# A change to a kernel

A Trainium2 kernel in raw Bass. Each change is traced through the code before it is run; then its result is given, and at the end why.

## The inputs

From the reference program:

~~~python
D_MODEL = 1024
BATCH = 1
SEQ = 256
DEPTH = 2
D_MIX = D_MODEL
HG_HEADS = 4
HG_DK = 64
HG_DV = 64
HG_QK = HG_HEADS * HG_DK
HG_W = HG_HEADS * HG_DV
GD_HEADS = 4
GD_DK = 128
GD_DV = 128
GD_QK = GD_HEADS * GD_DK
GD_W = GD_HEADS * GD_DV
RG_W = D_MIX - HG_W - GD_W
RG_BLOCKS = 4
RG_BD = RG_W // RG_BLOCKS
RG_C = 8.0
CONV_W = 4
D_FF = 2816
CHUNK = 64
EPS = 1e-6
SPLIT_SIZES = (HG_QK, HG_QK, HG_W, HG_W, GD_QK, GD_QK, GD_W, GD_W, GD_HEADS, GD_HEADS, RG_W, RG_W)
SPLIT_POINTS = tuple(int(p) for p in np.cumsum(SPLIT_SIZES)[:-1])
N_IN = int(sum(SPLIT_SIZES))
DEPTH_2 = 1
PLE_DIM = 256
RET_HEADS = 4
RET_QK_DIM = 256
RET_V_DIM = 512
RET_CHUNK = 128
RET_ROPE_BASE = 10000.0
DIL_GROUPS = ((128, 1), (512, 4), (2048, 16))
DIL_SLOTS = 8
DIL_HEAD_DIM = 64
DIL_BLOCK = 128
ROPE_THETA = 500000.0
ROPE_DIM = DIL_HEAD_DIM // 4
D_FF_2 = 4 * D_MODEL
RET_QK_W = RET_HEADS * RET_QK_DIM
RET_V_W = RET_HEADS * RET_V_DIM
DIL_HEADS = len(DIL_GROUPS) * DIL_SLOTS
def setup_inputs(seed=0):
    out = dict(first_inputs(seed))
    for name, value in second_inputs(seed + 1).items():
        if name != "x":
            out[name + "_2"] = value
    return out
def setup_inputs(seed=0):
    import zlib
    import numpy as np
    out = dict(_drawn_inputs(seed))
    spreads = {}
    factors = {'hg_norm_w': 4.696,
     'gd_norm_w': 3.373,
     'rg_br': 6.645,
     'rg_bi': 4.56,
     'norm_ffn2': 3.65,
     'b_gate_2': 8.0,
     'g_post_mix_2': 4.082,
     'g_pre_mlp_2': 12.963,
     'g_post_mlp_2': 19.656,
     'g_pre_ple_2': 33.549,
     'b_ple_gate_2': 64.0,
     'g_post_ple_2': 25.806}
    for name, (base, spread) in spreads.items():
        noise = np.random.default_rng([zlib.crc32(name.encode()), seed]).standard_normal(out[name].shape)
        drawn = base * np.exp(spread * noise) if base else spread * noise
        out[name] = jnp.asarray(drawn.astype(out[name].dtype))
    for name, factor in factors.items():
        out[name] = (out[name] * factor).astype(out[name].dtype)
    return out
~~~

## The kernel

This version passes the check below. Parts that the changes do not touch are left out, as marked.

~~~python
from contextlib import ExitStack
import numpy as np
import concourse.bass as bass
from concourse import mybir
ALU = mybir.AluOpType
ACT = mybir.ActivationFunctionType
AX = mybir.AxisListType
F32 = mybir.dt.float32
F32R = mybir.dt.float32r
I32 = mybir.dt.int32
P = 128
T = 256
NT = T // P
D = 1024
KD = D // P
DEPTH = 2
D_FF = 2816
PC = 256
PANEL = KD * PC
EPS = 1e-6
LEVELS = [64, 32, 16, 8, 4, 2, 1]
HG_H, HG_D = 4, 64
GD_H, GD_D = 4, 128
HP = P // 2
GATES0 = 4 * 256 + 4 * 512
RGX0 = GATES0 + 2 * GD_H
RET_H, RET_QK, RET_V = 4, 256, 512
# ... lines 28 to 34 stand in the diff
        ("g_post_ple_2", 8), ("b_gate_2", 16), ("b_ple_gate_2", 8), ("hg_lb", 4), ("hg_norm_w", 2),
        ("gd_norm_w", 2), ("gd_conv_w", 96), ("rg_conv_w", 16), ("rg_conv_b", 4), ("rg_br", 4),
# ... lines 37 to 89 left out
def build(nc, ap, out, stop_at=None):
    ctx = ExitStack()
    with ctx:
        def sb(name, shape, dt=F32):
            return ctx.enter_context(nc.sbuf_tensor(name, shape, dt))
        sems = {}
        def sem(name):
            if name not in sems:
                sems[name] = ctx.enter_context(nc.semaphore(name))
            return sems[name]
        raw = sb("raw", [P, RAW_SLOTS, PANEL])
        w_hi = sb("w_hi", [P, SPLIT_SLOTS, PANEL], F32R)
        w_lo = sb("w_lo", [P, SPLIT_SLOTS, PANEL], F32R)
# ... lines 103 to 107 left out
        u32 = sb("u32", [P, KD, T])
# ... lines 109 to 116 left out
        small = sb("small", [P, 160])
        bias = sb("bias", [P, 2])
        one_row = sb("one_row", [P, P])
        p32 = sb("p32", [P, 2, T])
        arena = sb("arena", [P, 17450])
        acc = ctx.enter_context(nc.psum_tensor("acc", [P, KD * T], F32))
        colb = ctx.enter_context(nc.psum_tensor("colb", [P, 3, 2 * T], F32))
        aux = ctx.enter_context(nc.psum_tensor("aux", [P, 2 * T], F32))
        bank = [acc[:, 512 * i:512 * i + 512] for i in range(4)]
        tail_c = {}
        def tail(l):
            return [colb[:, (tail_c[l] + i) % 3, :] for i in (2, 0, 1)] + [aux[:, :]]
        def c(name, i=0, n=1, rows=P):
            o = COL_AT[name] + i
            return cols[0:rows, o:o + n]
# ... lines 132 to 136 left out
        def view(at, *shape):
            n = int(np.prod(shape))
            v = arena[:, at:at + n]
            if len(shape) == 2:
                v = v.rearrange("p (a b) -> p a b", b=shape[1])
            if len(shape) == 3:
                v = v.rearrange("p (a b c) -> p a b c", b=shape[1], c=shape[2])
            return v
# ... lines 145 to 152 left out
        lt, sc = view(A0, 2, 4 * P), view(A0 + 1024, 2, 4 * P)
# ... lines 154 to 156 left out
        eq, xt, xx = view(A1, 4, P), view(A1 + 512, 2, 4 * P), view(A1 + 1536, 2, 2, 4 * HP)
        yl, rbeta = view(A1 + 2560, 2, 4 * HP), view(A1 + 2560, 4, T)
        dt_, vn = view(A1 + 3584, 2, 4 * P), view(A1 + 3584, 2, 4 * P)
        rr, vs = view(A1 + 1536, 4, P), view(A1 + 2048, 4, P)
        st, tmp = view(A1 + 2560, 4, P), view(A1 + 3072, 4, P)
        grs = lt.rearrange("p a (b t) -> p (a b) t", t=T)
        A2 = A1 + 4608
        hf, hq, hgate = view(A2, 2, T), view(A2 + 512, 2, T), view(A2 + 1024, 2, T)
# ... lines 165 to 171 stand in the diff
        rt, rrcp, rsq = view(A3 + 1536, 2, T), view(A3 + 2048, 2, T), view(A3 + 2560, 2, T)
# ... lines 173 to 175 left out
        hg_scores = [colb[:, 0, :], colb[:, 1, :], colb[:, 2, :], aux[:, :]]
# ... lines 177 to 183 stand in the diff
        halves = [slice(0, HP), slice(HP, P)]
# ... lines 185 to 219 left out
        schedule, panels, ops = [], [], []
# ... lines 221 to 227 left out
        def panel(src, kt, ncols, kind, xop, ready, **more):
            nonlocal n_col, n_act, n_dve, n_row
            r = dict(p=len(panels), src=src, kt=kt, nc=ncols, kind=kind, xop=xop, ready=ready, **more)
            if kind != "row" and early[0]:
                n_scaled[0] += 1
                r.update(xop=g_op(early[1]["ops"]), ready=[], gained=count["fill"] if early[0] == EARLY else None, scaled=n_scaled[0],
                         norm=count["norm"], fill=early[1], half=EARLY - early[0])
                early[0] -= 1
                fresh[0] = True
            elif kind != "row":
                r["fresh"], fresh[0] = fresh[0], False
            if kind != "row":
                r["c"] = n_col
                n_col += 1
                if r["by"] == "act":
                    n_act += 1
                    r["n"] = n_act
                else:
                    n_dve += 1
                    r["n"] = n_dve
                bank_users.append((r["by"], r["n"]))
            else:
                n_row += 1
            panels.append(r)
            schedule.append(("panel", r))
            return r
# ... lines 254 to 279 left out
        def step(name, **more):
            schedule.append((name, dict(panel=len(panels), nx=count["x"], op=len(ops), **more)))
        def g_op(n_ops):
            def get(kk):
                return tuple(gained_chunk(t, n_ops, kk // 2)[:, kk % 2, :] for t in (op_hi, op_lo))
# ... lines 285 to 313 left out
        def op_tiles(r):
            def get(kk):
                s = r["r"] % OP_SLOTS
                return op_hi[:, s, T * kk:T * kk + T], op_lo[:, s, T * kk:T * kk + T]
# ... lines 318 to 324 stand in the diff
                get = op_tiles(r)
            else:
                ready = base[0]
# ... lines 328 to 336 stand in the diff
            todo = None
            for i in range(n):
                g = panel(kpn(gate)[:, :, i * PC:(i + 1) * PC], KD, PC, "A", u_op, [("u_ready", 4 * f)],
                          by="act", evac=("silu_h", len(ops)))
# ... lines 341 to 354 left out
            row_gemm_panel(down, n - 1, todo, n == 1, True)
            x_update("half")
        def mixer(l):
# ... lines 358 to 365 stand in the diff
                step("op_lo", r=r)
                return r
# ... lines 368 to 382 left out
            cp(2560, PC, "A", ("silu", z[:, 0:2, :]))
# ... lines 384 to 404 stand in the diff
                for half in range(2):
# ... lines 406 to 408 left out
                    if half == 0:
# ... lines 410 to 429 stand in the diff
            if stop_at == "ffn1":
# ... lines 431 to 445 left out
            def cp(c0, kind, evac):
                return panel(w[:, :, c0:c0 + PC], KD, PC, kind, u_op, ready, by="act", evac=evac)["n"]
# ... lines 448 to 565 left out
        for i, (what, r) in enumerate(schedule):
# ... lines 567 to 569 left out
        def split_view(t, r):
            return t[:, r["p"] % SPLIT_SLOTS, 0:r["kt"] * r["nc"]]
# ... lines 572 to 578 left out
                eng.wait_ge(sem("panel_used"), r["panel"])
# ... lines 580 to 617 left out
                        sp.wait_ge(sem("w_lo_ready"), p - RAW_SLOTS + 1)
# ... lines 619 to 624 left out
        def _(pool):
            chain = [0]
            tt, ts = pool.tensor_tensor, pool.tensor_scalar
            def link(ins):
                chain[0] += 1
                ins.then_inc(sem("pool_chain"), 1)
                pool.wait_ge(sem("pool_chain"), chain[0])
# ... lines 632 to 640 left out
                pool.wait_ge(sem("rg_rcp"), l + 1)
# ... lines 642 to 660 left out
                pool.wait_ge(sem("act_evac"), r["evac"])
# ... lines 662 to 687 left out
            for what, r in schedule:
                if what in run:
                    run[what](r)
        @block.tensor
# ... lines 692 to 697 stand in the diff
                for name, v in r["ready"]:
                    if name not in late:
                        pe.wait_ge(sem(name), v)
                ready = dict(r["ready"])
                u_ready, op_ready = ready.get("u_ready"), ready.get("op_ready")
# ... lines 703 to 705 left out
                wh = split_view(w_hi, r).rearrange("p (k n) -> p k n", k=r["kt"])
                wl = split_view(w_lo, r).rearrange("p (k n) -> p k n", k=r["kt"])
                if r["kind"] == "row" and r["last"]:
                    pe.wait_ge(sem("w_lo_ready"), p + 1)
                    if op_ready:
                        pe.wait_ge(sem("op_ready"), op_ready)
                    for b in range(4):
                        for kk in range(r["kt"]):
                            xh, xl = r["xop"](kk)
                            for m in (2 * b, 2 * b + 1):
# ... lines 716 to 718 left out
                                last = mm(o, wl[:, kk, m_], xh, False, kk == r["kt"] - 1)
                        if b < 3:
                            last.then_inc(sem("acc_bank"), 1)
# ... lines 722 to 737 stand in the diff
                    for i, o in enumerate([colb[:, (r["c"] + i) % 3, :] for i in range(3)] + [aux[:, :]]):
# ... lines 739 to 742 left out
                        for m in range(2):
                            for kk in range(2):
                                xh, xl = r["xop"](kk)
# ... lines 746 to 750 left out
                elif r["kind"] == "W":
                    for ms in ((0, 1),) if r["half"] == 0 else ((0,), (1,)):
                        for part in range(3):
                            if part == 2:
                                pe.wait_ge(sem("w_lo_ready"), p + 1)
# ... lines 756 to 769 left out
                            pe.wait_ge(sem("w_lo_ready"), p + 1)
# ... lines 771 to 783 left out
                last.then_inc(sem("panel_used"), 1)
# ... lines 785 to 810 left out
                last.then_inc(sem("gd_ss"), 1)
# ... lines 812 to 821 left out
                last.then_inc(sem("rg_gates"), 1)
# ... lines 823 to 831 left out
            def gd_scores(r):
# ... lines 833 to 840 left out
                last.then_inc(sem("gd_scores"), 1)
            def gd_x0(r):
                l = r["l"]
                for j in range(NT):
                    pe.wait_ge(sem("gd_x"), 2 * l + j + 1)
                    for h in range(GD_H):
                        for b in halves:
                            at = slice(HP * h, HP * h + HP)
                            last = mm(bank[j][b, at], xx[b, j, 1, at], ident[b, b])
                    last.then_inc(sem("gd_x0"), 1)
            def gd_y(r):
# ... lines 852 to 857 stand in the diff
                            for b in halves:
                                last = mm(bank[2 + j][b, at], ltc[b, j, at], xx[b, j, 0, at])
                        else:
                            last = mm(bank[2 + j][halves[1], at], lto[halves[0], j, at], xx[halves[0], j, 0, at])
                    last.then_inc(sem("gd_y"), 1)
            def gd_z(r):
# ... lines 864 to 880 left out
                    last.then_inc(sem("gd_z"), 1)
# ... lines 882 to 884 left out
                    pe.wait_ge(sem("act_evac"), r["evac"])
# ... lines 886 to 908 left out
            def hg_out(r):
# ... lines 910 to 920 left out
                for n in range(3):
                    if n:
                        pe.wait_ge(sem("gd_tok"), 3 * l + n)
                    else:
                        pe.wait_ge(sem("gd_solved"), 2 * l + 2)
                    for h in range(GD_H):
# ... lines 927 to 932 stand in the diff
                def new_values(j, b):
                    pe.wait_ge(sem("gd_r"), 2 * l + j + 1)
                    for h in range(GD_H):
                        last = mm(tail(l)[b][:, hs[h]], xt[:, j, hs[h]], rr[:, h, :])
                    last.then_inc(sem("gd_vn"), 1)
                new_values(0, 2)
                pe.wait_ge(sem("hg_sq"), l + 1)
                mm(tail(l)[1], head_ones, sq[:, 0:2, :].rearrange("p a b -> p (a b)")).then_inc(sem("hg_sum"), 1)
                pe.wait_ge(sem("gd_vs"), l + 1)
                for h in range(GD_H):
                    last = mm(tail(l)[0][:, hs[h]], ktok[:, h, :], vs[:, h, :])
                last.then_inc(sem("gd_state"), 1)
                pe.wait_ge(sem("gd_state_copied"), l + 1)
                for h in range(GD_H):
# ... lines 947 to 958 stand in the diff
# ... lines 959 to 963 left out
            def ret_scores(r):
                h = r["h"]
                if h == 0:
                    pe.wait_ge(sem("roped"), 2)
                    pe.wait_ge(sem("act_evac"), r["evac"])
# ... lines 969 to 1004 left out
                pe.wait_ge(sem("act_evac"), r["evac"])
# ... lines 1006 to 1067 left out
        def _(act):
            chain = [0]
            def link(ins):
                chain[0] += 1
                ins.then_inc(sem("act_chain"), 1)
                act.wait_ge(sem("act_chain"), chain[0])
# ... lines 1074 to 1077 left out
                    act.wait_ge(sem("panel_used"), p - SPLIT_SLOTS + 1)
# ... lines 1079 to 1081 left out
            def split_hi_to(p):
                while n_hi[0] <= min(p, n_panels - 1):
                    split_hi(panels[n_hi[0]])
                    n_hi[0] += 1
# ... lines 1086 to 1100 left out
                        act.wait_ge(sem("panel_used"), r["p"] + 1)
# ... lines 1102 to 1116 left out
                            act.wait_ge(sem("panel_used"), r["p"] + 1)
# ... lines 1118 to 1125 left out
                    act.wait_ge(sem("panel_used"), r["p"] + 1)
# ... lines 1127 to 1148 left out
                ins.then_inc(sem("act_evac"), 1)
            def ln_exp_tables():
                act.preload_act_table_set("natural_log_exp_and_others")
# ... lines 1152 to 1164 left out
                        act.wait_ge(sem("panel_used"), r["panel"])
# ... lines 1166 to 1215 left out
                    act.wait_ge(sem("panel_used"), ops[r["r"] - OP_SLOTS]["panel"] + 1)
# ... lines 1217 to 1233 left out
                act.wait_ge(sem("gd_conv"), 2 * (6 * l + i + 1))
# ... lines 1235 to 1239 left out
            def gd_ss(r):
                l = r["l"]
                ln_exp_tables()
                act.wait_ge(sem("gd_ss"), l + 1)
                flat = sq[:, :, :].rearrange("p a b -> p (a b)")
                act.activation(flat, acc[:, :], ACT.Ln, bias=bias_eps).then_inc(sem("gd_ss_read"), 1)
                act.wait_ge(sem("gd_ss_read"), l + 1)
                act.activation(flat[:, 0:1024], flat[:, 0:1024], ACT.Exp, scale=-0.5, bias=bias_lndk)
                act.activation(flat[:, 1024:2048], flat[:, 1024:2048], ACT.Exp, scale=-0.5).then_inc(sem("gd_rn"), 1)
            def rg_gates(r):
                l = r["l"]
                act.wait_ge(sem("rg_gates"), l + 1)
                for g in range(2):
                    for t in range(2):
                        ins = act.activation(r_ig[:, 2 * g + t, :], bank[g][:, T * t:T * t + T], ACT.Sigmoid,
                                             bias=c(("rg_br", "rg_bi")[g], 2 * l + t))
                ins.then_inc(sem("rg_gates_read"), 1)
                act.wait_ge(sem("rg_gates_read"), l + 1)
# ... lines 1258 to 1281 stand in the diff
                act.activation(de[:, n % 4, :], de[:, n % 4, :], ACT.Exp).then_inc(sem("hg_e"), 1)
            def gd_reset(l, j):
                yl4 = yl[:, j, :].rearrange("p (h t) -> p h t", t=HP)
                act.activation(yl4, bc(k("half_ident", 0, HP), 1, 4), ACT.Copy).then_inc(sem("gd_reset"), 1)
            def gd_x0(r):
                l = r["l"]
                for j in range(NT):
                    act.wait_ge(sem("gd_x0"), 2 * l + j + 1)
                    act.activation(xx[:, j, 0, :], bank[j][:, 0:4 * HP], ACT.Copy).then_inc(sem("gd_xx"), 1)
                for j in range(NT):
                    gd_reset(l, j)
            def gd_y(r):
                l, i = r["l"], r["i"]
                if i == 6:
                    b = halves[1]
                    for j in range(NT):
                        act.wait_ge(sem("gd_y"), 12 * l + 10 + j + 1)
# ... lines 1299 to 1302 left out
                    act.wait_ge(sem("gd_z"), 12 * l + 2 * (i - 1) + j + 1)
# ... lines 1304 to 1325 left out
                    act.wait_ge(sem("gd_turned"), 3 * l + n + 1)
                    dst = vtok[:, n, :] if n < 2 else ktok.rearrange("p a b -> p (a b)")
                    act.activation(dst, aux[:, :], ACT.Copy).then_inc(sem("gd_tok"), 1)
# ... lines 1329 to 1344 left out
                        .then_inc(sem("gd_orstd"), 1)
# ... lines 1346 to 1356 left out
                    act.wait_ge(sem("op_ready"), r["op"] - 2)
# ... lines 1358 to 1373 left out
            def dil(r):
                def weights(a):
                    act.wait_ge(sem("dil_max"), a + 1)
                    d = ds_[a % 4]
                    for j in range(NT):
                        at, n = (0, 3 * P) if j == 0 else (3 * P, 6 * P)
                        ins = act.activation(d[:, at:at + n], d[:, at:at + n], ACT.Exp,
                                             bias=dneg[:, 2 * a + j:2 * a + j + 1],
# ... lines 1382 to 1389 left out
                for p in range(DIL_S // 2):
                    weights(2 * p)
                    weights(2 * p + 1)
                    turned(2 * p)
# ... lines 1394 to 1404 stand in the diff
        @block.vector
        def _(dve):
            chain = [0]
            def link(ins):
                chain[0] += 1
                ins.then_inc(sem("dve_chain"), 1)
                dve.wait_ge(sem("dve_chain"), chain[0])
            normed = [0]
            tt, ts, stt = dve.tensor_tensor, dve.tensor_scalar, dve.scalar_tensor_tensor
            def split_lo(r):
                p = r["p"]
                dve.wait_ge(sem("w_hi_ready"), p + 1)
                tt(split_view(w_lo, r), raw[:, p % RAW_SLOTS, 0:r["kt"] * r["nc"]],
                   split_view(w_hi, r).bitcast(F32), ALU.subtract).then_inc(sem("w_lo_ready"), 1)
            n_lo = [0]
            def split_lo_to(p):
                while n_lo[0] <= min(p, n_panels - 1) and not panels[n_lo[0]].get("gained"):
# ... lines 1422 to 1428 stand in the diff
                if r["kind"] in ("row", "W", "P"):
                    return
                src = colb[:, r["c"] % 3, :]
                if r.get("scaled"):
                    dve.wait_ge(sem("rstd_ready"), r["norm"])
                if r.get("scaled") or r["by"] == "dve":
                    dve.wait_ge(sem("panel_used"), r["p"] + 1)
                if r.get("scaled"):
                    s = src[:, 0:T * max(r["nc"] // P, 1)].rearrange("p (a t) -> p a t", t=T)
                    tt(s, s, bc(rstd[:, :], 1, r["nc"] // P), ALU.mult).then_inc(sem("scaled"), 1)
                    split_lo_to(r["p"] + 2)
                if r["by"] != "dve":
                    return
                if r.get("scaled"):
                    dve.wait_ge(sem("scaled"), r["scaled"])
                what = r["evac"]
                if what[0] == "h":
                    n = what[1]
                    dve.wait_ge(sem("act_evac"), what[2])
                    if n >= 2:
                        dve.wait_ge(sem("op_hi_ready"), n - 1)
                        dve.wait_ge(sem("op_ready"), n - 1)
                    tt(hid[:, n % 2, :], act_t[:, n % 2, :], src, ALU.mult).then_inc(sem("dve_evac"), 1)
                else:
                    dve.tensor_copy(what[1], src[0:what[3], 0:T]).then_inc(sem("dve_evac"), 1)
                    dve.wait_ge(sem("dve_evac"), r["n"])
            def relu2(r):
                dve.wait_ge(sem("act_evac"), r["evac"])
                n = r["r"]
                dve.wait_ge(sem("op_hi_ready"), n - 1)
                dve.wait_ge(sem("op_ready"), n - 1)
# ... lines 1460 to 1467 left out
                tt(op_lo[:, s, :], src, op_hi[:, s, :].bitcast(F32), ALU.subtract).then_inc(sem("op_ready"), 1)
# ... lines 1469 to 1490 left out
                dve.wait_ge(sem("panel_used"), r["panel"])
# ... lines 1492 to 1603 left out
            def rg_conv(r):
                l = r["l"]
                dve.wait_ge(sem("act_evac"), r["evac"])
                conv("rg_xc", xc, rg_in, lambda tap, t: c("rg_conv_w", 8 * l + 2 * tap + t), range(4), lambda t: c("rg_conv_b", 2 * l + t))
            def gd_conv(r):
                l, i = r["l"], r["i"]
                dve.wait_ge(sem("act_evac"), r["evac"])
                conv("gd_conv", qkv[:, 2 * i:2 * i + 2, :], gd_in[:, 2 * i:2 * i + 2, :],
                     lambda tap, t: c("gd_conv_w", 48 * l + 12 * tap + 2 * i + t), range(3))
            def gd_ss(r):
                l = r["l"]
# ... lines 1615 to 1625 stand in the diff
                for t in range(2):
# ... lines 1627 to 1633 stand in the diff
                dve.wait_ge(sem("gd_qk"), l + 1)
                link(tt(eq, qkv[:, 0:4, P:T], eq, ALU.mult))
                dve.tensor_copy(dlast, dt_[:, 0, :].rearrange("p (h t) -> p h t", t=P)[:, :, P - 1])
                dve.wait_ge(sem("gd_scores"), l + 1)
                for j in range(NT):
                    link(tt(lt[:, j, :], bank[j], dt_[:, j, :], ALU.mult))
                    rb = rbeta[:, :, P * j:P * j + P]
# ... lines 1641 to 1654 stand in the diff
                    if i < 6:
                        dve.wait_ge(sem("gd_y"), 12 * l + 2 * (i - 1) + j + 1)
                        dve.wait_ge(sem("gd_reset"), 10 * l + 2 * (i - 1) + j + 1)
# ... lines 1658 to 1678 stand in the diff
                l, i = r["l"], r["n"]
# ... lines 1680 to 1686 left out
                tt(dv[:, :, 0, :], mid, cv[:, :, 0, :], ALU.subtract).then_inc(sem("hg_de"), 1)
            def hg_products(l, i):
                n = ([P] + LEVELS)[i]
                dve.wait_ge(sem("hg_e"), 8 * l + i + 1)
                dv = de[:, i % 4, :].rearrange("p (b two n) -> p b two n", two=2, n=n)
                tt(dv[:, :, 1, :], dv[:, :, 1, :], by_block(hq, n)[:, :, 1, :], ALU.mult)
                tt(dv[:, :, 0, :], dv[:, :, 0, :], by_block(hk, n)[:, :, 0, :], ALU.mult).then_inc(sem("hg_qk"), 1)
            def hg_collect(l, n):
# ... lines 1695 to 1706 left out
                if n == 8:
                    link(ins)
                    v = [t[halves[1]].rearrange("p a b t -> p (a b) t") for t in (hat, hatc)]
                    ins = dve.tensor_copy(v[0][:, :, HP:P], v[1])
                ins.then_inc(sem("hg_copied"), 1)
# ... lines 1712 to 1719 stand in the diff
                    hg_collect(l, n - 1)
            def hg_out(r):
                l = r["l"]
                hg_collect(l, 8)
# ... lines 1724 to 1761 stand in the diff
                    dve.wait_ge(sem("dec_loaded"), 16)
# ... lines 1763 to 1771 left out
            def ya_(r):
                dve.wait_ge(sem("panel_used"), r["panel"])
                dve.tensor_copy(ya.rearrange("p a b -> p (a b)"), acc[:, :]).then_inc(sem("ya_ready"), 1)
# ... lines 1775 to 1778 left out
                dve.wait_ge(sem("act_evac"), r["evac"])
# ... lines 1780 to 1832 left out
                dve.wait_ge(sem("act_evac"), r["evac"])
# ... lines 1834 to 1836 left out
                dve.wait_ge(sem("panel_used"), r["panel"])
# ... lines 1838 to 1840 left out
            def mixed(r):
                i = r["i"]
                s = slice(2 * i, 2 * i + 2)
                dve.wait_ge(sem("act_evac"), r["evac"])
# ... lines 1845 to 1847 left out
                if i < 2:
                    dve.wait_ge(sem("op_hi_ready"), r["dil_op"])
                    dve.wait_ge(sem("op_ready"), r["dil_op"])
                tt(u32[:, s, :], yb[:, s, :], ya[:, s, :], ALU.add).then_inc(sem("mixed_ready"), 1)
            def ple(r):
                dve.wait_ge(sem("act_evac"), r["evac"])
                for b in range(4):
                    g = gate_t[:, 2 * b:2 * b + 2, :].rearrange("p a b -> p (a b)")
                    tt(g, g, ple_e[:, 2 * b:2 * b + 2, :].rearrange("p a b -> p (a b)"), ALU.mult)\
# ... lines 1857 to 1863 stand in the diff
                   "ple": ple, "relu2": relu2, "setup": setup, "setup_rest": setup_rest, "gate_rcp": gate_rcp,
# ... lines 1865 to 1867 left out
            dve.memset(one_row[:, :], 1.0).then_inc(sem("ones_set"), 1)
# ... lines 1869 to 1913 left out
~~~

## The check

Each version is built for the chip and then run in the instruction-level simulator with its race detector on. The run must end, and the outputs must be finite and agree with the reference within bounds. A version can fail by a data race, a semaphore race, a deadlock, NaN or inf, wrong values, a read of memory that it has not written, or a refusal by the build. The simulator fills memory that was never written with NaN and refuses most reads of bytes that still belong to an earlier tile.

## Change 1, to the kernel above

~~~diff
--- before.py
+++ after.py
@@ -28,7 +28,7 @@
 DIL_G, DIL_S, DIL_D = 3, 8, 64
 DIL_HALF = DIL_D // 4 // 2
 RAW_SLOTS, SPLIT_SLOTS, OP_SLOTS = 3, 2, 4
-AHEAD = ("gd_ss", "spread", "rg_scan", "hg_prep")
+AHEAD = ("gd_ss", "spread")
 EARLY = 2
 COLS = [("norm_ffn1", 16), ("norm_mix", 16), ("norm_ffn2", 16), ("norm_final", 8), ("g_pre_mix_2", 8),
         ("g_post_mix_2", 8), ("g_pre_mlp_2", 8), ("g_post_mlp_2", 8), ("g_pre_ple_2", 8),
@@ -165,7 +165,7 @@
         hv, rgate = view(A2 + 1536, NT, T), view(A2 + 2048, 2, T)
         rg_in = view(A2 + 2560, 2, T + 3)
         A3 = A2 + 2560 + 2 * (T + 3)
-        hk, hcum, ho = view(A3, 2, T), view(A3 + 512, 2, T), view(A3 + 512, 2, T)
+        hk, hcum, ho = u32[:, 2:4, :], u32[:, 4:6, :], view(A3 + 512, 2, T)
         hat, hatc = view(A3 + 1024, 2, 4, P), view(A3 + 2560, 2, 4, HP)
         hax = view(A3 + 2048, 2, 2 * P)
         xc, r_ig = view(A3, 2, T), view(A3 + 512, 4, T)
@@ -177,7 +177,7 @@
         hrs = act_t[:, 0, :]
         gcol = small[:, 0:16]
         gexp = small[:, 16:20]
-        dlast = small[:, 136:140]
+        dlast, bgexp = small[:, 136:140], small[:, 140:144]
         sp4 = small[:, 20:24]
         lbv, omlb = small[:, 24:28], small[:, 28:32]
         neg_a = small[0:8, 32:34]
@@ -318,7 +318,7 @@
             return get
         def kpn(w):
             return w.rearrange("(k p) n -> p k n", p=P)
-        def row_gemm_panel(w, i, r, first, last, base=None):
+        def row_gemm_panel(w, i, r, first, last, base=None, woven=False):
             if r is not None:
                 ready = [("op_ready", r["r"] + 1)]
                 r["panel"] = len(panels)
@@ -328,9 +328,10 @@
                 get = (lambda kk, i=i: base[1](2 * i + kk))
             if first and acc_reader[0]:
                 ready = ready + [acc_reader[0]]
-            panel(kpn(w)[:, 2 * i:2 * i + 2, :], 2, D, "row", get, ready, first=first, last=last)
+            p = panel(kpn(w)[:, 2 * i:2 * i + 2, :], 2, D, "row", get, ready, first=first, last=last, woven=woven)
             if last:
                 count["group"] += 1
+            return p
         def ffn(layer, gain, gate, up, down):
             f = pre_norm(gain, KD * layer)
             n = D_FF // PC
@@ -358,8 +359,8 @@
             f = pre_norm("norm_mix", KD * l)
             w = kpn(ap["w_in"][l])
             ready = [("u_ready", 4 * f)]
-            def cp(c0, n, kind, evac, by="act"):
-                return panel(w[:, :, c0:c0 + n], KD, n, kind, u_op, ready, by=by, evac=evac)["n"]
+            def cp(c0, n, kind, evac, by="act", **more):
+                return panel(w[:, :, c0:c0 + n], KD, n, kind, u_op, ready, by=by, evac=evac, **more)["n"]
             def y_operand(i, ready):
                 r = operand(u32[:, 2 * i:2 * i + 2, :].rearrange("p a b -> p (a b)"), [ready])
                 step("op_hi", r=r)
@@ -384,21 +385,22 @@
             step("gd_conv", l=l, i=5, evac=e)
             step("gd_ss", l=l)
             step("gate_cum", l=l)
-            cp(256, PC, "A", ("sigmoid", hf))
+            f = cp(256, PC, "A", ("sigmoid", hf))
             step("rg_gates", l=l)
             e = cp(0, PC, "A", ("silu", hq))
+            step("hg_log", l=l, evac=f)
+            step("rg_scan", l=l)
             step("spread", l=l)
-            step("rg_scan", l=l)
+            step("hg_cum", l=l, evac=e)
+            for n in range(3):
+                step("hg_exponents", l=l, n=n)
             d = cp(RGX0 + PC, PC, "A", ("gelu", rgate))
             step("gd_scores", l=l)
             cp(768, PC, "A", ("silu", hgate))
+            step("gd_x0", l=l)
+            step("hg_first", l=l)
+            e = cp(512, PC, "B", ("copy", hv, 0), next_later=True)
             step("rg_end", l=l, evac=d)
-            step("gd_x0", l=l)
-            step("hg_prep", l=l, evac=e)
-            for n in range(3):
-                step("hg_exponents", l=l, n=n)
-            e = cp(512, PC, "B", ("copy", hv, 0))
-            y_rg = y_operand(3, ("rg_y", l + 1))
             n = 0
             for i in range(1, 7):
                 step("gd_y", l=l, i=i)
@@ -410,20 +412,26 @@
                         step("gd_z", l=l, i=i)
                     if n <= 9 and (half == 0 or i <= 3) and n + 2 < 8:
                         step("hg_exponents", l=l, n=n + 2)
-            step("hg_out", l=l)
+                if i == 2:
+                    y_rg = y_operand(3, ("rg_y", l + 1))
+                if i in (3, 5):
+                    step("split_ahead", n=len(panels) + (i == 5))
             acc_reader[0] = ("gd_solved", 2 * l + 2)
-            row_gemm_panel(ap["w_out"][l], 3, y_rg, True, False)
+            woven = row_gemm_panel(ap["w_out"][l], 3, y_rg, True, False, woven=True)
+            step("hg_out", l=l, woven=woven)
             step("gd_chunks", l=l)
             y_hg = y_operand(0, ("hg_y", l + 1))
             step("gd_norm", l=l)
             row_gemm_panel(ap["w_out"][l], 0, y_hg, False, False)
             tail_c[l] = n_col
             ready = [("gd_orstd", 2 * l + 1)]
+            step("gd_out", l=l, i=0)
+            y_gd = y_operand(1, ("gd_out", 2 * l + 1))
             e = cp(2560 + PC, PC, "A", ("silu", z[:, 2:4, :]))
-            step("gd_out", l=l, evac=e)
-            for i in range(2):
-                y_gd = y_operand(1 + i, ("gd_out", 2 * l + i + 1))
-                row_gemm_panel(ap["w_out"][l], 1 + i, y_gd, False, i == 1)
+            step("gd_out", l=l, i=1, evac=e)
+            row_gemm_panel(ap["w_out"][l], 1, y_gd, False, False)
+            y_gd = y_operand(2, ("gd_out", 2 * l + 2))
+            row_gemm_panel(ap["w_out"][l], 2, y_gd, False, True)
             x_update("whole")
         for l in range(DEPTH):
             ffn(l, "norm_ffn1", ap["ffn1_gate"][l], ap["ffn1_up"][l], ap["ffn1_down"][l])
@@ -692,6 +700,20 @@
         def _(pe):
             def mm(o, a, b, start=True, stop=True):
                 return pe.matmul(o, a, b, start=start, stop=stop, skip_group_check=True)
+            def row_part(r, part):
+                wh = split_view(w_hi, r).rearrange("p (k n) -> p k n", k=r["kt"])
+                wl = split_view(w_lo, r).rearrange("p (k n) -> p k n", k=r["kt"])
+                op_ready = dict(r["ready"]).get("op_ready")
+                if part == 1:
+                    pe.wait_ge(sem("w_lo_ready"), r["p"] + 1)
+                if part == 2 and op_ready:
+                    pe.wait_ge(sem("op_ready"), op_ready)
+                for kk in range(r["kt"]):
+                    xh, xl = r["xop"](kk)
+                    for m in range(KD):
+                        last = mm(acc[:, T * m:T * m + T], (wh, wl, wh)[part][:, kk, P * m:P * m + P], (xh, xh, xl)[part],
+                                  r["first"] and part == 0 and kk == 0 and m % 2 == 0, False)
+                return last
             def gemm(r):
                 p = r["p"]
                 late = ("u_ready", "op_ready")
@@ -722,16 +744,10 @@
                 elif r["kind"] == "row":
                     if op_ready:
                         pe.wait_ge(sem("op_hi_ready"), op_ready)
-                    for part in range(3):
-                        if part == 1:
-                            pe.wait_ge(sem("w_lo_ready"), p + 1)
-                        if part == 2 and op_ready:
-                            pe.wait_ge(sem("op_ready"), op_ready)
-                        for kk in range(r["kt"]):
-                            xh, xl = r["xop"](kk)
-                            for m in range(KD):
-                                last = mm(acc[:, T * m:T * m + T], (wh, wl, wh)[part][:, kk, P * m:P * m + P], (xh, xh, xl)[part],
-                                          r["first"] and part == 0 and kk == 0 and m % 2 == 0, False)
+                    for part in range(1 if r["woven"] else 3):
+                        last = row_part(r, part)
+                    if r["woven"]:
+                        return
                 elif r["kind"] == "P":
                     pe.wait_ge(sem("w_lo_ready"), p + 1)
                     pe.wait_ge(sem("op_ready"), op_ready)
@@ -852,6 +868,8 @@
                 l, i = r["l"], r["i"]
                 for j in range(NT):
                     pe.wait_ge(sem("gd_xx"), 12 * l + 2 * (i - 1) + j + 1)
+                    if i == 1:
+                        pe.wait_ge(sem("gd_sc"), 2 * l + j + 1)
                     for h in range(GD_H):
                         at = slice(HP * h, HP * h + HP)
                         if i < 6:
@@ -927,6 +945,10 @@
                         src = qkv[:, 8 + h, P * n:P * n + P] if n < 2 else qkv[:, 4 + h, 0:P]
                         last = pe.transpose(aux[:, P * h:P * h + P], src, ident)
                     last.then_inc(sem("gd_turned"), 1)
+                    if n < 2:
+                        last = row_part(r["woven"], n + 1)
+                    if n == 1:
+                        last.then_inc(sem("panel_used"), 1)
             def gd_chunks(r):
                 l = r["l"]
                 hs = [slice(P * h, P * h + P) for h in range(GD_H)]
@@ -947,12 +969,14 @@
                     last = mm(tail(l)[1][:, hs[h]], qkv[:, 4 + h, P:T], st[:, h, :])
                 last.then_inc(sem("gd_ks"), 1)
                 new_values(1, 3)
+                o = [tail(l)[(2, 0)[h // 2]][:, T * (h % 2):T * (h % 2) + T] for h in range(GD_H)]
+                pe.wait_ge(sem("gd_vn0_copied"), l + 1)
+                for h in range(GD_H):
+                    mm(o[h][:, 0:P], vn[:, 0, hs[h]], sc[:, 0, hs[h]], h % 2 == 0, True)
+                    mm(o[h][:, P:T], st[:, h, :], eq[:, h, :], False, False)
                 pe.wait_ge(sem("gd_vn_copied"), l + 1)
                 for h in range(GD_H):
-                    o = tail(l)[(2, 0)[h // 2]][:, T * (h % 2):T * (h % 2) + T]
-                    mm(o[:, 0:P], vn[:, 0, hs[h]], sc[:, 0, hs[h]])
-                    mm(o[:, P:T], vn[:, 1, hs[h]], sc[:, 1, hs[h]], True, False)
-                    last = mm(o[:, P:T], st[:, h, :], eq[:, h, :], False, True)
+                    last = mm(o[h][:, P:T], vn[:, 1, hs[h]], sc[:, 1, hs[h]], False, True)
                     if h % 2:
                         last.then_inc(sem("gd_o"), 1)
             def gd_norm(r):
@@ -1258,24 +1282,26 @@
                 for t in range(2):
                     ins = act.activation(rt[:, t, :], r_ig[:, t, :], ACT.Tanh, scale=sp4[:, 2 * l + t:2 * l + t + 1])
                 ins.then_inc(sem("rg_tanh"), 1)
+            def hg_log(r):
+                ln_exp_tables()
+                act.wait_ge(sem("hg_f"), r["l"] + 1)
+                act.activation(hcum, hcum, ACT.Ln).then_inc(sem("hg_logf"), 1)
             def rg_scan(r):
                 l = r["l"]
+                act.wait_ge(sem("rg_tanh"), l + 1)
+                link(act.activation(rrcp, rt, ACT.Ln, bias=one_row[:, 0:1]))
+                act.activation(rrcp, rrcp, ACT.Exp, scale=-1.0).then_inc(sem("rg_rcp"), 1)
                 act.wait_ge(sem("rg_tc"), l + 1)
                 link(act.activation(rsq, rsq, ACT.Ln))
                 act.activation(rsq, rsq, ACT.Exp, scale=0.5).then_inc(sem("rg_root"), 1)
             def spread(r):
                 l = r["l"]
-                ln_exp_tables()
                 act.wait_ge(sem("gates_diff"), l + 1)
                 act.activation(dt_, dt_, ACT.Exp)
                 act.activation(eq, acc[:, 1024:2048].rearrange("p (h t) -> p h t", t=T)[:, :, P:T], ACT.Exp)
                 act.activation(gexp, gcol[:, 12:16], ACT.Exp).then_inc(sem("gates_read"), 1)
-            def hg_prep(r):
-                l = r["l"]
-                act.preload_act_table_set("natural_log")
-                act.wait_ge(sem("hg_f"), l + 1)
-                act.activation(hcum, hcum, ACT.Ln).then_inc(sem("hg_logf"), 1)
-                ln_exp_tables()
+            def split_ahead(r):
+                split_hi_to(r["n"])
             def hg_exponents(r):
                 l, n = r["l"], r["n"]
                 act.wait_ge(sem("hg_de"), 8 * l + n + 1)
@@ -1394,11 +1420,11 @@
                     turned(2 * p + 1)
             run = {"panel": panel, "norm_sum": norm_sum, "op_hi": op_hi_, "setup": setup, "gate_rows": gate_rows,
                    "gd_conv": gd_conv, "gd_ss": gd_ss, "rg_gates": rg_gates, "rg_scan": rg_scan, "spread": spread,
-                   "hg_prep": hg_prep, "hg_exponents": hg_exponents, "gd_x0": gd_x0, "gd_y": gd_y, "gd_z": gd_z, "hg_out": hg_out,
+                   "hg_log": hg_log, "split_ahead": split_ahead, "hg_exponents": hg_exponents, "gd_x0": gd_x0, "gd_y": gd_y, "gd_z": gd_z, "hg_out": hg_out,
                    "gd_chunks": gd_chunks, "gd_norm": gd_norm, "ret_sines": ret_sines, "ret_values": ret_values,
                    "ret_norm": ret_norm, "dil_sines": dil_sines, "dil_turn": dil_turn, "dil": dil}
             for what, r in schedule:
-                if what in AHEAD + ("gate_rows", "gd_conv", "rg_gates", "gd_chunks"):
+                if what in AHEAD + ("gate_rows", "gd_conv", "rg_gates", "gd_chunks", "hg_log"):
                     split_hi_to(r["panel"] + 1)
                 if what in run:
                     run[what](r)
@@ -1422,7 +1448,7 @@
                     split_lo(panels[n_lo[0]])
                     n_lo[0] += 1
             def panel(r):
-                split_lo_to(r["p"] + 1)
+                split_lo_to(r["p"] + (0 if r.get("next_later") else 1))
                 if r.get("scaled") and r["half"] == 0:
                     split_lo_to(r["p"] + 2)
                     fill(r["fill"])
@@ -1615,11 +1641,8 @@
                 dve.wait_ge(sem("gd_rn"), l + 1)
                 tt(qkv[:, 0:8, :], qkv[:, 0:8, :], sq[:, :, :], ALU.mult).then_inc(sem("gd_qk"), 1)
             def rg_scan(r):
-                l = r["l"]
-                dve.wait_ge(sem("rg_tanh"), l + 1)
+                dve.wait_ge(sem("rg_tanh"), r["l"] + 1)
                 ts(rsq, rt, 1e-19, None, ALU.max).then_inc(sem("rg_tc"), 1)
-                link(ts(rrcp, rt, 1.0, None, ALU.add))
-                dve.reciprocal(rrcp, rrcp).then_inc(sem("rg_rcp"), 1)
             def rg_end(r):
                 l = r["l"]
                 dve.wait_ge(sem("rg_ab"), l + 1)
@@ -1627,7 +1650,11 @@
                     ins = dve.tensor_tensor_scan(r_ig[:, t, :], rt[:, t, :], r_ig[:, 2 + t, :], 0.0, ALU.mult, ALU.add)
                 link(ins)
                 dve.wait_ge(sem("act_evac"), r["evac"])
-                tt(u32[:, 6:8, :], r_ig[:, 0:2, :], rgate, ALU.mult).then_inc(sem("rg_y"), 1)
+                link(tt(u32[:, 6:8, :], r_ig[:, 0:2, :], rgate, ALU.mult))
+                dve.memset(hat[halves[1], :, :, 0:HP], 0.0)
+                dve.memset(hatc, 0.0).then_inc(sem("rg_y"), 1)
+            def split_ahead(r):
+                split_lo_to(r["n"])
             def gd_scores(r):
                 l = r["l"]
                 dve.wait_ge(sem("gates_read"), l + 1)
@@ -1641,14 +1668,15 @@
                     l4 = lt[:, j, :].rearrange("p (h t) -> p h t", t=P)
                     c4, o4, x4, n4 = (v.rearrange("p (h t) -> p h t", t=HP)
                                       for v in (ltc[:, j, :], lto[:, j, :], xx[:, j, 1, :], xx[:, j, 0, :]))
-                    tt(sc[:, j, :], bank[2 + j], dt_[:, j, :], ALU.mult)
                     lo, hi = halves
                     for dst, src in ((c4[lo], (lo, slice(0, 4), lo)), (c4[hi], (hi, slice(0, 4), hi)), (o4[lo], (lo, slice(0, 4), hi))):
                         ins = stt(dst, l4[src], -1.0, rb[src], ALU.mult, ALU.mult)
                     link(ins)
                     link(tt(n4, c4, bc(k("masks", 5 * HP, HP), 1, 4), ALU.mult))
                     tt(x4, bc(k("half_ident", 0, HP), 1, 4), n4, ALU.add).then_inc(sem("gd_x"), 1)
-                    dve.memset(xt[hi, j, :].rearrange("p (h t) -> p h t", t=P)[:, :, 0:HP], 0.0)
+                for j in range(NT):
+                    tt(sc[:, j, :], bank[2 + j], dt_[:, j, :], ALU.mult).then_inc(sem("gd_sc"), 1)
+                    dve.memset(xt[halves[1], j, :].rearrange("p (h t) -> p h t", t=P)[:, :, 0:HP], 0.0)
             def gd_y(r):
                 l, i = r["l"], r["i"]
                 for j in range(NT):
@@ -1658,21 +1686,24 @@
                         dve.copy_predicated(yl[:, j, :].rearrange("p (h t) -> p h t", t=HP),
                                             bc(k("masks_t", (5 - i) * HP, HP).bitcast(I32), 1, 4),
                                             bank[2 + j][:, 0:4 * HP].rearrange("p (h t) -> p h t", t=HP)).then_inc(sem("gd_y_copied"), 1)
-            def hg_prep(r):
+            def hg_log(r):
                 l = r["l"]
                 dve.wait_ge(sem("act_evac"), r["evac"])
                 for t in range(2):
                     ins = ts(hf[:, t, :], hf[:, t, :], omlb[:, 2 * l + t:2 * l + t + 1], lbv[:, 2 * l + t:2 * l + t + 1], ALU.mult, ALU.add)
                 link(ins)
                 ts(hcum, hf, 1e-19, None, ALU.max).then_inc(sem("hg_f"), 1)
-                ts(hk, hf, -1.0, 1.0, ALU.mult, ALU.add)
-                dve.memset(hat[halves[1], :, :, 0:HP], 0.0)
-                dve.memset(hatc, 0.0)
-                link(ts(hq, hq, HG_D ** -0.5, None, ALU.mult))
+                link(ts(hk, hf, -1.0, 1.0, ALU.mult, ALU.add))
+            def hg_cum(r):
+                l = r["l"]
+                dve.wait_ge(sem("act_evac"), r["evac"])
+                ts(hq, hq, HG_D ** -0.5, None, ALU.mult)
                 dve.wait_ge(sem("hg_logf"), l + 1)
                 for t in range(2):
                     ins = dve.tensor_tensor_scan(hf[:, t, :], one_row[:, 0:1].broadcast_to([P, T]), hcum[:, t, :], 0.0, ALU.mult, ALU.add)
                 link(ins)
+            def hg_first(r):
+                hg_products(r["l"], 0)
             def by_block(v, n):
                 return v.rearrange("p a b -> p (a b)").rearrange("p (b two n) -> p b two n", two=2, n=n)
             def hg_exponents(r):
@@ -1712,8 +1743,6 @@
                 dve.wait_ge(sem("hg_copied"), 9 * l + n + 1)
             def hg_level(r):
                 l, n = r["l"], r["n"]
-                if n == 0:
-                    hg_products(l, 0)
                 if n + 1 < 8:
                     hg_products(l, n + 1)
                 if n:
@@ -1724,38 +1753,40 @@
                 dve.wait_ge(sem("gd_solved"), 2 * l + 2)
             def gd_chunks(r):
                 l = r["l"]
-                dve.wait_ge(sem("gd_tok"), 3 * l + 3)
                 v4 = [vtok[:, j, :].rearrange("p (h t) -> p h t", t=P) for j in range(2)]
                 def col(v):
                     return bc(v, 2, P)
                 def beta(j):
                     return col(gcol[:, 8 * j:8 * j + 4])
+                dve.wait_ge(sem("gd_tok"), 3 * l + 1)
                 tt(rr, v4[0], beta(0), ALU.mult).then_inc(sem("gd_r"), 1)
+                dve.wait_ge(sem("gd_tok"), 3 * l + 2)
+                tt(tmp, v4[1], beta(1), ALU.mult)
+                stt(bgexp, gcol[:, 8:12], -1.0, gexp, ALU.mult, ALU.mult)
                 dve.wait_ge(sem("gd_vn"), 2 * l + 1)
                 tt(vs, tail(l)[2].rearrange("p (h t) -> p h t", t=P), col(dlast), ALU.mult).then_inc(sem("gd_vs"), 1)
-                dve.tensor_copy(vn[:, 0, :], tail(l)[2])
+                dve.tensor_copy(vn[:, 0, :], tail(l)[2]).then_inc(sem("gd_vn0_copied"), 1)
                 dve.wait_ge(sem("hg_rstd"), l + 1)
                 for t in range(2):
                     ins = stt(u32[:, t, :], ho[:, t, :], c("hg_norm_w", l), hrs[:, T * t:T * t + T], ALU.mult, ALU.mult)
                 link(ins)
                 tt(u32[:, 0:2, :], u32[:, 0:2, :], hgate, ALU.mult).then_inc(sem("hg_y"), 1)
                 dve.wait_ge(sem("gd_ks"), l + 1)
-                link(tt(tmp, tail(l)[1].rearrange("p (h t) -> p h t", t=P), col(gexp), ALU.mult))
-                link(tt(tmp, v4[1], tmp, ALU.subtract))
-                tt(rr, tmp, beta(1), ALU.mult).then_inc(sem("gd_r"), 1)
+                for h in range(GD_H):
+                    ins = stt(rr[:, h, :], tail(l)[1][:, P * h:P * h + P], bgexp[:, h:h + 1], tmp[:, h, :], ALU.mult, ALU.add)
+                ins.then_inc(sem("gd_r"), 1)
                 dve.wait_ge(sem("gd_vn"), 2 * l + 2)
                 dve.tensor_copy(vn[:, 1, :], tail(l)[3]).then_inc(sem("gd_vn_copied"), 1)
             def gd_out(r):
-                l = r["l"]
-                for i in range(2):
-                    s = slice(2 * i, 2 * i + 2)
-                    if i:
-                        dve.wait_ge(sem("act_evac"), r["evac"])
-                    y = u32[:, 2 + 2 * i:4 + 2 * i, :]
-                    dve.wait_ge(sem("gd_orstd"), 2 * l + i + 1)
-                    link(stt(y, tail(l)[(2, 0)[i]].rearrange("p (a t) -> p a t", t=T), c("gd_norm_w", l), grs[:, s, :],
-                             ALU.mult, ALU.mult))
-                    tt(y, y, z[:, s, :], ALU.mult).then_inc(sem("gd_out"), 1)
+                l, i = r["l"], r["i"]
+                s = slice(2 * i, 2 * i + 2)
+                if i:
+                    dve.wait_ge(sem("act_evac"), r["evac"])
+                y = u32[:, 2 + 2 * i:4 + 2 * i, :]
+                dve.wait_ge(sem("gd_orstd"), 2 * l + i + 1)
+                link(stt(y, tail(l)[(2, 0)[i]].rearrange("p (a t) -> p a t", t=T), c("gd_norm_w", l), grs[:, s, :],
+                         ALU.mult, ALU.mult))
+                tt(y, y, z[:, s, :], ALU.mult).then_inc(sem("gd_out"), 1)
             def ret_scores(r):
                 h = r["h"]
                 if h == 0:
@@ -1857,7 +1888,7 @@
                         .then_inc(sem("gated_ready"), 1)
             run = {"panel": panel, "op_lo": op_lo_, "gained": gained, "x_update": x_update, "gate_rows": gate_rows,
                    "rg_conv": rg_conv, "gd_conv": gd_conv, "gd_ss": gd_ss, "rg_scan": rg_scan, "rg_end": rg_end,
-                   "spread": spread, "gd_scores": gd_scores, "gd_y": gd_y, "hg_prep": hg_prep, "hg_exponents": hg_exponents,
+                   "spread": spread, "gd_scores": gd_scores, "gd_y": gd_y, "hg_log": hg_log, "hg_cum": hg_cum, "hg_first": hg_first, "split_ahead": split_ahead, "hg_exponents": hg_exponents,
                    "hg_level": hg_level, "hg_out": hg_out, "gd_chunks": gd_chunks, "gd_out": gd_out,
                    "ret_scores": ret_scores, "ret_norm": ret_norm, "ya": ya_,
                    "dil_rope": dil_rope, "dil": dil, "gate_ya": gate_ya, "mixed": mixed, "yb": yb_, "dil_end": dil_end,
~~~

### Trace

1. Hunks in diff order.
   - `AHEAD` loses two names.
   - `hk`, `hcum` move from the arena to `u32[:, 2:4]` and `u32[:, 4:6]`.
   - `bgexp` is new, at `small[:, 140:144]`.
   - Row panels gain `woven`.
   - The mixer schedule is reordered: `hg_log`, `hg_cum`, `hg_first`, `split_ahead`, a split `gd_out`.
   - PE gains `row_part`, a `gd_sc` wait, woven parts in `hg_out`, and earlier output matmuls on `gd_vn0_copied`.
   - ACT takes over `rrcp` and `rg_rcp`.
   - DVE drops the reciprocal, moves the `hat`/`hatc` memsets to `rg_end`, and moves the `sc` product behind both `gd_x`.
   - DVE `gd_chunks` waits `gd_tok` one block at a time and uses `bgexp`.

2. `hk`/`hcum` in `u32`. Is another `u32` value still live? `rg_y` uses chunks 6:8, `hg_y` 0:2, and `gd_out` i=0 and i=1 use 2:4 and 4:6. `hk` is read in `hg_products`, on DVE, before DVE runs `gd_out`. `hcum` is read by the scan in `hg_cum`, also on DVE. The u operand was split before panel `f` could run, and `hg_log` waits for that panel's evacuation. The chunks are free.

3. Arena aliases. `r_ig` covers A3+512..1536, `rt` A3+1536..2048, `rsq` A3+2560..3072. `hat` covers A3+1024..2048 and `hatc` A3+2560..3072. The memsets of `hat` and `hatc` follow `link(tt(u32[:, 6:8, :], ...))`, so the DVE reads of `r_ig` and `rt` are complete, and `rg_ab` was waited for earlier in `rg_end`. That is the reason `hk` and `hcum` had to leave A3: `hg_log` now runs while `xc` and `r_ig` are live.

4. Woven panel. `gemm` runs part 0 and returns before `panel_used`. `hg_out` runs `row_part(woven, 1)` at n=0 and part 2 at n=1, then increments `panel_used`; the next panel comes later, so counts stay in order. Could it deadlock? Part 1 needs `w_lo_ready` p+1. DVE reaches it through `split_ahead` with n=len(panels)=p at i=3. For i=5, p+1 needs `panel_used` >= p, and panel p-1, the `hv` panel, is complete by then. The operand comes from `y_rg` at i=2, after `rg_end`. No cycle appears.

5. `gd_sc`. PE `gd_y` at i=1 writes `bank[2 + j]`; DVE reads that bank for `sc`. PE waits `gd_sc` 2l+j+1, so for l=0 the values are 1 and 2, and both are incremented. `gd_x0` writes `bank[j]`, bank 0 or 1, while DVE reads bank 2 or 3. Different banks do not collide.

6. Output matmuls. For h=0, `o[0][:, 0:P]` has start true, clearing the whole bank's bits; `[P:T]` and h=1 have start false and overwrite, since their bits are clear. h=2 does the same in the other bank. The final `vn[:, 1]` matmul adds. The Trainium skill on PSUM gives this as the legal idiom: `first_mm` only on the first matmul in the bank, disjoint columns for the rest. `tail[2]` is drained before `gd_vn0_copied`; `tail[0]` before `gd_state_copied`. Values agree.

7. `rr`, `tmp`, `bgexp`. New: `rr = ks*(-beta*gexp) + beta*v`, equal to the old `(v - gexp*ks)*beta`. `bgexp` is written by DVE and read several instructions and a `link` later. Whether small columns 140:144 have another user is in omitted lines.

8. `ktok`. Old DVE waited `gd_tok` 3l+3 before `gd_r`, so PE's `mm(tail(l)[0][:, hs[h]], ktok[:, h, :], vs[:, h, :])` was ordered behind the third copy. New DVE waits only 3l+1 and 3l+2. PE itself waits 3l+1 and 3l+2 in `hg_out`, then `gd_r`, `hg_sq`, `gd_vs`; none of these printed counts is 3l+3. The order stands only if ACT's `hg_sq` producer follows the third token copy; that line is omitted, so this stays open.

9. The RG gate handover. Old DVE order was `ts(rsq, rt, ...)`, then a linked add, then `dve.reciprocal(rrcp, rrcp).then_inc(sem("rg_rcp"), 1)`. So `pool.wait_ge(sem("rg_rcp"), l + 1)` also proved that DVE's read of `rt` was complete. New ACT does `link(act.activation(rrcp, rt, ACT.Ln, ...))`, then Exp with `rg_rcp`, all before `act.wait_ge(sem("rg_tc"), l + 1)`. Values agree: exp(-ln(1+t)) is 1/(1+t), and the bias column is 1.0.

10. Who writes `rt` next? `rg_end` scans with `rt[:, t, :]` as the decay coefficient after `rg_ab`, yet ACT left tanh there, and neither the DVE nor the ACT code of `rg_scan` converts it. The conversion (1-t)/(1+t) needs `rrcp`, and Pool is the engine that waits for it. So Pool overwrites `rt` between `rg_rcp` and `rg_ab`.

11. Trip l=0: ACT sets `rg_tanh`=1. DVE's `ts(rsq, rt, 1e-19, None, ALU.max)` may start, or be held behind earlier DVE work. ACT, also released, sets `rg_rcp`=1 without hearing from DVE. Pool passes `rg_rcp` and writes `rt`. DVE's read has only `rg_tc` as its signal, consumed by ACT on the way to `rg_root`. Unless some wait of Pool, such as one for `rg_root`, covers that read before its first write to `rt`, the two are unordered. The Trainium skill's overview calls the engines independent processors, ordered only by semaphores. Pool's body after its `rg_rcp` wait is omitted; `rg_root` is naturally needed only for the `rsq` product, which is separate.

12. `gd_out` split. i=0 precedes the z panel and reads `tail[2]`, whose bank is not the z panel's `colb[tail_c % 3]`, which is `tail[1]`; i=1 waits the evacuation. Operand counts `gd_out` 2l+1 and 2l+2 match. This closes.

13. Weighing: values and counts agree, and no deadlock shows. Two orderings that the old DVE code carried have lost their printed carrier: Pool's rewrite of `rt` against DVE's read, and PE's read of `ktok` against ACT's third copy. Each could still be closed by an omitted line, but the `rt` one most likely is not. The forecast is a data race, with a pass the main alternative.

Verdict before the run: it fails with a data race (chance of passing: 42 in 100).

### Result

The version failed with a data race.

~~~text
RaceCondition: Single-core race (core 0)
READ(arena) without proper synchronization with prior op WRITE(arena) which is Activation instruction #211, but this READ is only synchronized with Activation instructions through #210.
Prior Instruction I-17389 : ACT Activation wait:S[gd_turned]>=3 out=[dt.float32@arena_set+5120:[[17450, 128], [1, 512]]] in=[dt.float32@aux_set:[[512, 128], [1, 512]], 0, 1, 0] func=ActivationFunctionType.Copy  update:S[gd_tok]++1
Current Instruction I-4275 :  PE Matmult wait:S[gd_vs]>=1 out=[dt.float32@colb_set+1024:[[1536, 128], [1, 128]]] in=[dt.float32@arena_set+8228:[[17450, 128], [1, 128]], dt.float32@arena_set+5120:[[17450, 128], [1, 128]]] start_tensor_calc=True stop_tensor_calc=True tile_size=(128, 128) tile_position=(0, 0) 
~~~

## Trying a fix

Step 8 found this: ACT #211 is the third token copy, `gd_turned` >= 3 into `ktok` at arena column 5120. The PE matmul pairs it with `vs` at 8228, knowing ACT only through #210. PE must itself wait for `gd_tok` 3l+3; DVE's early start can then stay.

~~~diff
--- before.py
+++ after.py
@@ -961,4 +961,5 @@
                 pe.wait_ge(sem("hg_sq"), l + 1)
                 mm(tail(l)[1], head_ones, sq[:, 0:2, :].rearrange("p a b -> p (a b)")).then_inc(sem("hg_sum"), 1)
+                pe.wait_ge(sem("gd_tok"), 3 * l + 3)
                 pe.wait_ge(sem("gd_vs"), l + 1)
                 for h in range(GD_H):
~~~

The new wait counts all three ACT copies of the layer, so `ktok` is complete before the state matmul. It also orders ACT's last read of `aux` before `new_values(1, 3)` overwrites that bank. PE has already raised `gd_turned` to 3l+3, so a deadlock is unlikely. The reported race lies after the gate handover of step 11, which makes an `rt` race less likely. The remaining risk is a later fault, such as another user of small columns 140:144. Chance of passing: 80 in 100.

The patched version passed the check.

The run confirms that the wait closes the reported race and that no second fault stood behind it in the simulator; the patched version was not run on a chip. The patch cures the fault: PE waits for the very copy it reads. It gives up no part of the change. Placing the 3l+3 wait in DVE's `gd_chunks` ahead of `gd_vs` would also do, but would hold DVE for an order that PE needs.

## Why change 1 failed

Before the change, DVE's wait for the third token copy stood ahead of `gd_r` and `gd_vs`, so PE inherited that order through DVE. The new counts that DVE waits for, 3l+1 and 3l+2, do not carry it.

The deciding rule is in the message and in the Trainium skill's overview: engines run independently and are ordered only by semaphores. On a chip PE could read stale `ktok` whenever the copy lags, so the hazard is real there.

The trace in hindsight. The outcome was forecast chiefly from a wrong cause, the `rt` handover; step 8 held the real pair but left it open.

Step 8 is right: none of PE's printed waits reaches 3l+3. Its doubt about `hg_sq` is settled by the message: PE is not ordered behind the third copy.

Step 13 is false in "the `rt` one most likely is not": the patched version keeps the ACT and DVE code of steps 9 to 11, adds one wait, and passes the race detector. So in the simulated program either an order that the printed lines do not show protects `rt`, or Pool does not write it there; Pool's body is left out. Steps 10 and 11 rested on Pool's omitted body, a guess. The patched run also settles, for the simulator only, step 7's doubt about the omitted users of `small` columns.

To carry over. When a change splits or weakens a wait on one engine, list every later access on other engines that relied on its highest value through a semaphore chain, and check that each is still ordered behind the work that the value counts, by its own wait or through another chain.
